# A change to a kernel

A Trainium2 kernel in raw Bass. Each change is traced through the code before it is run; then its result is given, and at the end why.

## The inputs

From the reference program:

~~~python
D_MODEL = 1024
BATCH = 1
SEQ = 256
DEPTH = 2
A_HEADS = 4
A_HEAD_DIM = 128
D_A = A_HEADS * A_HEAD_DIM
CHUNK = 128
B_GROUPS = 4
D_B = D_MODEL - D_A
B_CONV = 3
D_IN_AB = 2 * D_A + 3 * D_B
D_RNN = D_MODEL
LRU_HEADS = 8
LRU_HEAD_DIM = D_RNN // LRU_HEADS
C_CONV = 4
LRU_C = 8.0
N_GROUPS = 4
EXPERTS_PER_GROUP = 8
N_EXPERTS = N_GROUPS * EXPERTS_PER_GROUP
TOP_K = 2
D_EXPERT = 512
MOE_BLOCK = 128
N_EVEN = (DEPTH + 1) // 2
N_ODD = DEPTH // 2
EPS = 1e-6
POOL_WINDOWS = (2, 4, 8, 16)
POOL_GROUPS = len(POOL_WINDOWS)
POOL_GROUP_DIM = D_MODEL // 8
POOL_DIM = POOL_GROUPS * POOL_GROUP_DIM
POOL_WMAX = max(POOL_WINDOWS)
HEAD_DIM = 64
N_Q_HEADS = D_MODEL // 128
N_KV_HEADS = 2
GQA_GROUP = N_Q_HEADS // N_KV_HEADS
ATTN_DIM = N_Q_HEADS * HEAD_DIM
KV_DIM = N_KV_HEADS * HEAD_DIM
WINDOW = 128
BLOCK = 128
ROPE_THETA = 500000.0
ROT_DIM = HEAD_DIM // 4
N_BRANCHES = 2
IN_DIM = POOL_DIM + ATTN_DIM + 2 * KV_DIM + N_BRANCHES * D_MODEL
D_FF = 2816
def setup_inputs(seed=0):
    out = dict(first_inputs(seed))
    for name, value in second_inputs(seed + 1).items():
        if name != "x":
            out[name + "_2"] = value
    return out
def setup_inputs(seed=0):
    import zlib
    import numpy as np
    out = dict(_drawn_inputs(seed))
    spreads = {}
    factors = {'c_b_a': 8.0,
     'c_b_x': 5.849,
     'moe_b_rg': 4.089,
     'q_norm_2': 8.0,
     'k_norm_2': 8.0,
     'sinks_2': 46.118}
    for name, (base, spread) in spreads.items():
        noise = np.random.default_rng([zlib.crc32(name.encode()), seed]).standard_normal(out[name].shape)
        drawn = base * np.exp(spread * noise) if base else spread * noise
        out[name] = __import__('jax').numpy.asarray(drawn.astype(out[name].dtype))
    for name, factor in factors.items():
        out[name] = (out[name] * factor).astype(out[name].dtype)
    return out
~~~

## The kernel

This version passes the check below. Parts that the changes do not touch are left out, as marked.

~~~python
import numpy as np
import concourse.bass as bass
from concourse import mybir
from concourse.alu_op_type import AluOpType as ALU
F32 = mybir.dt.float32
I32 = mybir.dt.int32
BF16 = mybir.dt.bfloat16
F32R = mybir.dt.float32r
ACTF = mybir.ActivationFunctionType
X = mybir.AxisListType.X
P = 128
D = 1024
KD = D // P
# ... lines 14 to 18 left out
N_GROUPS, PER_GROUP = 4, 8
N_EXP = N_GROUPS * PER_GROUP
D_EXP = 512
FE = D_EXP // P
CAP = 32
QUAD = P // CAP
QUADS = N_EXP // QUAD
D_FF = 2816
GF = 2
N_GRP = D_FF // P // GF
HD = 64
N_Q, N_KV = 8, 2
# ... lines 31 to 36 left out
RING = 6
CHUNK = 256
RING_F = KD * CHUNK
EXP_F = KD * D_EXP
WORK_F = 8320
SCRATCH_F = 10080
def constant_table():
    i = np.arange(P)
    parts = [("ident", np.eye(P)), ("ones", np.ones((P, P))), ("mean", np.full((P, P), 1.0 / D))]
    parts.append(("causal", (i[None, :] <= i[:, None]) * 1.0))
    parts.append(("before", (i[:, None] < i[None, :]) * 1.0))
    parts.append(("eps", np.full((P, 1), EPS)))
    parts.append(("iota", np.tile(np.arange(CAP, dtype=np.float64), (P, 1))))
    parts.append(("rank_g", np.tile(N_GROUPS - np.arange(N_GROUPS), (P, 1))))
    parts.append(("rank_e", np.tile(N_EXP - np.arange(N_EXP), (P, 1))))
# ... lines 52 to 54 left out
    for name, v in (("cos", np.cos(ang)), ("sin", np.sin(ang))):
        parts.append((name, v.reshape(TT, P, HALF_ROT).transpose(1, 0, 2).reshape(P, TT * HALF_ROT)))
    cnt = np.stack([1.0 / np.minimum(np.arange(EDGE) + 1, w) for w in WINDOWS])
    parts.append(("rcount", np.tile(cnt.reshape(1, -1), (P, 1))))
    q, k = i[:, None], np.arange(2 * P)[None, :]
    diff = q + P - k
    parts.append(("band", np.where((diff >= 0) & (diff < P), 0.0, NEG)))
    where, at = {}, 0
    for name, v in parts:
        where[name] = (at, v.shape[1])
        at += v.shape[1]
    return where, np.concatenate([v for _, v in parts], axis=1).astype(np.float32)
def small_layout():
# ... lines 68 to 73 left out
    where, at = {}, 0
    for name, n in cols:
        where[name] = (at, n)
        at += n
    return where, at
def dense_chunks():
# ... lines 80 to 88 left out
        return lambda f: f(n, l)[:, c0:c0 + 512].reshape(2, 4, HD, 512).swapaxes(1, 2).reshape(P, -1)
    chunks = []
    chunks += [(("ab", j), cols("ab_w_in", 0, c * CHUNK), True) for j, c in enumerate((2, 3, 6, 7, 8, 9, 4, 5, 0, 1))]
    chunks += [(("ab", 10 + c), cols("ab_w_out", 0, c * CHUNK), True) for c in range(4)]
    chunks += [(("lru", c), cols("c_w_in", 0, (4 + c) * CHUNK), True) for c in range(4)]
    chunks += [(("lru", n), heads_of(n, 0), False) for n in ("c_w_a", "c_w_x")]
    chunks += [(("lru", 4 + c), cols("c_w_in", 0, c * CHUNK), True) for c in range(4)]
    chunks += [(("lru", 8 + c), cols("c_w_out", 0, c * CHUNK), True) for c in range(4)]
    ffn_order = [("g", 0), ("u", 0), ("g", 1), ("u", 1)]
    for n in range(N_GRP):
        ffn_order += [("d", n)] + ([("g", n + 2), ("u", n + 2)] if n + 2 < N_GRP else [])
    for l in range(2):
        for s, w in ((f"f1{l}", "w_ffn1"), (f"m{l}", None), (f"f2{l}", "w_ffn2")):
            if w:
                for kind, g in ffn_order:
                    piece = rows(w + "_down_2", l, g) if kind == "d" else cols(w + "_gu_2", l, g * CHUNK + (D_FF if kind == "u" else 0))
                    chunks.append(((s, kind, g), piece, True))
                continue
            chunks += [((s, j), cols("w_in_2", l, c * CHUNK), True) for j, c in enumerate([2, 3, 4, 0, 1] + list(range(5, 13)))]
            chunks.append(((s, "pool_w"), heads_of("pool_w_2", l), False))
            chunks += [((s, "wp", c), cols("w_pool_branch_2", l, c * 512, 512), False) for c in range(2)]
            chunks += [((s, "wa", c), attn_rows("w_attn_branch_2", l, c * 512), False) for c in range(2)]
            chunks += [((s, 13 + c), cols("w_out_2", l, c * CHUNK), True) for c in range(4)]
    return chunks
class Signal:
    def __init__(self, nc, name, known, step=1):
        self.sem, self.step, self.n = nc.alloc_semaphore(name), step, 0
        self.name, self.known, self.at = name, known.get(name), {}
    def up(self, *event):
        self.n += self.step
        self.at[event] = self.n
        return self.sem
    def value(self, event):
        return self.step if self.known is None else self.known[event]
class Waiting:
    def __init__(self, e):
        self.e, self.seen = e, {}
    def wait_ge(self, signal, *event):
        value = signal.value(event)
        if self.seen.get(signal.name, 0) < value:
            self.seen[signal.name] = value
            self.e.wait_ge(signal.sem, value)
def build(nc, a, out, known):
    G, V, S, TE = nc.gpsimd, nc.vector, nc.scalar, nc.tensor
    PE, ACT, DVE, POOL, SP = (Waiting(e) for e in (nc.tensor, nc.scalar, nc.vector, nc.gpsimd, nc.sync))
    mm = nc.tensor.matmul
    signals = []
    def signal(name, step=1):
        s = Signal(nc, name, known, step)
        signals.append(s)
        return s
    products = signal("products")
    rounded = signal("rounded")
    acted = signal("acted")
    remainder = signal("remainder")
    vec = signal("vec")
    pooled = signal("pooled")
    x_loaded, consts_loaded, small_loaded = (signal(n, 16) for n in ("x_loaded", "consts_loaded", "small_loaded"))
# ... lines 147 to 152 stand in the diff
    n_const = sum(n for _, n in cw.values())
    base = (nc.sbuf_base + 63) // 64 * 64
    top = [base]
    def place(name, n, dt=F32, at=None):
        if at is None:
            at = top[0]
            top[0] += (4 * n + 63) // 64 * 64
        return nc.alloc_sbuf_tensor_at(name, [P, n], dt, offset=at)[:, :], at
    def k_view(ap, n):
        return ap.rearrange("p (k n) -> p k n", n=n)
    consts, _ = place("consts", n_const)
    small, _ = place("small", n_small)
    xflat, _ = place("xT", KD * T)
    hflat, _ = place("hT", KD * T)
    xT, hT = k_view(xflat, T), k_view(hflat, T)
    work, work_at = place("work", WORK_F)
    rinv, _ = place("rinv", T + 8)
    root_inverse, rinv, of_token = rinv, rinv[:, 0:T], rinv[:, T:T + TT]
    both = [place(n, KD)[0] for n in ("gain_both", "gain_squared")]
    most_tokens, _ = place("most_tokens", 2, I32)
    zeros, _ = place("zeros", 256, F32)
    zeros = nc.alloc_sbuf_tensor_at("zeros16", [P, 512], BF16, offset=_)[:, :]
    probe, _ = place("probe", 1)
    w_route = [k_view(place(f"routers{l}", KD * (N_GROUPS + N_EXP))[0], N_GROUPS + N_EXP) for l in range(2)]
    dense, dense_at = place("dense_ring", RING * RING_F)
    dense_ring = [dense[:, s * RING_F:(s + 1) * RING_F] for s in range(RING)]
    ring3, ring3_at = place("expert_ring_a", 3 * EXP_F)
    lent, lent_at = place("expert_ring_b", 3 * EXP_F)
    assert top[0] <= nc.sbuf_top
    expert_ring = [m[:, s * EXP_F:(s + 1) * EXP_F] for m in (ring3, lent) for s in range(3)]
    extra = [dense[:, s * EXP_F:(s + 1) * EXP_F] for s in range(3)]
    w_halves = [[place(f"w_{h}{i}", RING_F, F32R, lent_at + 4 * (2 * i + j) * RING_F)[0]
                 for j, h in enumerate(("hi", "lo"))] for i in range(2)]
    h_halves = [k_view(place(f"h_{h}", KD * T, F32R, lent_at + 4 * (4 + j) * RING_F)[0], T)
                for j, h in enumerate(("hi", "lo"))]
    hid_halves = [[place(f"hid_{h}{i}", GF * T, F32R, ring3_at + 4 * (2 * i + j) * GF * T)[0]
                   for j, h in enumerate(("hi", "lo"))] for i in range(2)]
    scratch, _ = place("scratch", SCRATCH_F, F32, ring3_at + 16 * GF * T)
    ps = nc.alloc_psum_tensor("ps", [P, 8, 512], F32)
    bank = [ps[:, b, :] for b in range(8)]
    again_done = {(l, tag): (nc.alloc_semaphore(f"pe_{tag}{l}"), nc.alloc_semaphore(f"act_{tag}{l}"),
                             nc.alloc_semaphore(f"dve_{tag}{l}"),
                             [nc.alloc_semaphore(f"matrix{s}_{tag}{l}") for s in range(RING)],
                             nc.alloc_semaphore(f"shift_{tag}{l}"))
                  for l in range(2) for tag in ("more", "rest")}
    turns = nc.alloc_semaphore("turns")
    def C(name):
        return consts[:, cw[name][0]:cw[name][0] + cw[name][1]]
    def small_of(name, at=0, n=None):
        c0, width = sw[name]
        return small[:, c0 + at:c0 + at + (width - at if n is None else n)]
    def view(m, at, n, w=T):
        return m[:, at:at + n * w].rearrange("p (k t) -> p k t", k=n)
    PAD_B = 2
    x_tok = view(work, 0, TT, D)
    ab_y, ab_cen = view(work, 0, KD), view(work, 0, TT, D_A)
    v_tok_ab = view(work, 2048, TT, D_A)
# ... lines 210 to 216 left out
    at = [0]
    def wk(n, m=work):
        at[0] += n
        return m[:, at[0] - n:at[0]]
# ... lines 221 to 223 left out
    silu_g, hid, hidT = ([wk(2 * P) for _ in range(2)] for _ in range(3))
    pick, pick_g, spread = wk(TT * P), wk(TT * P), wk(T)
    lg = k_view(wk(TT * (N_GROUPS + N_EXP)), N_GROUPS + N_EXP)
    posm, gates, chosen, tmp_e, one1 = (k_view(wk(TT * N_EXP), N_EXP) for _ in range(5))
    gmx, goh = k_view(wk(TT * 8), 8), k_view(wk(TT * N_GROUPS), N_GROUPS)
    assert at[0] <= WORK_F
# ... lines 230 to 238 left out
    at[0] = 0
# ... lines 240 to 247 left out
    assert at[0] <= SCRATCH_F
    at[0] = 0
# ... lines 250 to 252 left out
    poolT, poolY, oT = (k_view(wk(4 * T), T) for _ in range(3))
    v_tok = k_view(wk(TT * P), P)
    small_q = wk(2 * TT * U + 64 + 4 * TT * U * HALF_ROT)
    assert at[0] <= NORM_F
    y_halves = [k_view(place(f"y_{h}", KD * T, F32R, work_at + 4 * j * KD * T)[0], T) for j, h in enumerate(("hi", "lo"))]
    ms = small_q[:, 0:TT * U].rearrange("p (a u) -> p a u", a=TT)
    stat = small_q[:, TT * U:TT * U + 64]
    rt = [small_q[:, 104 + i * TT * U * HALF_ROT:104 + (i + 1) * TT * U * HALF_ROT].rearrange(
        "p (a u c) -> p a u c", a=TT, u=U) for i in range(4)]
    o_tok = view(work, 0, TT, D)
    chunks = dense_chunks()
    order = [key for key, _, _ in chunks]
    place_of = {key: n % RING for n, key in enumerate(order)}
    halved = [key for key, _, split in chunks if split]
    turn = {key: n for n, key in enumerate(halved)}
    splits = set(halved)
    def slot(key):
        return dense_ring[place_of[key]]
    def tile_of(ap, key, f):
        if key[1] == "d":
            return ap[:, f * D:(f + 1) * D]
        return k_view(ap, CHUNK)[:, :, f * P:(f + 1) * P]
    def half_of(key, f, j):
        ap = w_halves[turn[key] % 2][j][:, f * D:(f + 1) * D]
        return ap if key[1] == "d" else k_view(ap, P)
    def weights(key):
        return [w.rearrange("p (f j n) -> p f j n", f=2, n=P) for w in w_halves[turn[key] % 2]]
    STAGES = ["ab", "moe0", "lru", "moe1", "f10", "m0", "f20", "f11", "m1", "f21"]
    LATER = STAGES[4:]
    before = dict(zip(STAGES, ["in"] + STAGES))
    GAIN = {"ab": small_of("norm_mix_g", 0, KD), "moe0": small_of("norm_ffn_g", 0, KD),
            "lru": small_of("norm_mix_g", KD, KD), "moe1": small_of("norm_ffn_g", KD, KD)}
    for l in range(2):
        GAIN[f"f1{l}"] = small_of("ln_ffn1_2", l * KD, KD)
        GAIN[f"m{l}"] = small_of("ln_mix_2", l * KD, KD)
        GAIN[f"f2{l}"] = small_of("ln_ffn2_2", l * KD, KD)
    GAIN["f10"] = both[0]
    FINAL = small_of("norm_final_g")
    def after_of(s):
        return STAGES[STAGES.index(s) + 1] if s != STAGES[-1] else None
    halves_free = {"ab": None, "lru": None, "f10": None,
                   "m0": (("f10", "u", N_GRP - 1), 1), "f20": (("m0", 12), 1), "f11": (("f20", "u", N_GRP - 1), 1),
                   "m1": (("f11", "u", N_GRP - 1), 1), "f21": (("m1", 12), 1)}
    hT_free = {"ab": None, "moe0": (remainder, "h", "ab", KD - 1), "lru": (products, "h_tok", "moe0", 3),
               "moe1": (vec, "bx", 3), "f10": (products, "h_tok", "moe1", 3)}
    def x_event(s, q):
        p = before[s]
        if p == "in":
            return (acted if q % 2 == 0 else vec), "x", p, q
        return (vec, "mx", int(p[3]), QUADS - 1, q) if p.startswith("moe") else (vec, "x", p, q)
    def over_tiles(row):
        return row.unsqueeze(1).to_broadcast([P, 2, T])
    def seq(ins, *event):
        ins.then_inc(vec.up(*event), 1)
        DVE.e.wait_ge(vec.sem, vec.n)
        DVE.seen[vec.name] = vec.n
    def pool_seq(ins, *event):
        ins.then_inc(pooled.up(*event), 1)
        POOL.e.wait_ge(pooled.sem, pooled.n)
    def pair(ap, q):
        return ap[:, 2 * q:2 * q + 2, :]
    def two(b):
# ... lines 315 to 320 stand in the diff
        taken = [("a", i) for i in range(3)] + x3 + [("b", i) for i in range(3)]
        for n in range(N_MATRIX):
            if len(taken) == N_MATRIX:
                break
            if taken[n] not in spare or len(taken) <= N_MATRIX - 9:
                taken.append(taken[n])
        last, after = {}, []
        for n, where in enumerate(taken):
            after.append(last.get(where))
            last[where] = n
        return taken, after, last
    PLACES = [places(l) for l in range(2)]
    def matrix_event(l, pr, s):
        ring, i = PLACES[l][0][pr * RING + s]
        at = {"a": 0, "b": 3, "x": 6}[ring] + i
        return (expert_ring + extra)[at], (matrix_loaded + extra_loaded)[at]
    FURTHER = [expert_ring[0:3] + expert_ring[4:6] + [extra[EXTRA[l][1][0] // 2]] for l in range(2)]
    def read_by(l, n):
        pr, s = divmod(n, RING)
        return ("gu", l, pr, s // 2) if s < 4 else ("down", l, pr)
    def last_of(l, *where):
        return read_by(l, PLACES[l][2][where])
    def pe_program(_):
        emptied = [()] * 8
        def claim(b, *by):
            if emptied[b]:
                PE.wait_ge(*emptied[b])
            emptied[b] = by
        def triple(o, w, x, start, stop, **kw):
            mm(o, w[0], x[0], start=start, stop=False, **kw)
            mm(o, w[0], x[1], start=False, stop=False, **kw)
            return mm(o, w[1], x[0], start=False, stop=stop, **kw)
        def mean(s, q):
            if q == 0:
                claim(0, acted, "rms", s)
            PE.wait_ge(acted, "sq", s, q)
            for k in (2 * q, 2 * q + 1):
                ins = mm(bank[0][:, 0:T], C("mean"), hT[:, k, :], start=k == 0, stop=k == KD - 1)
            if q == 3:
                ins.then_inc(products.up("ms", s), 1)
        def square_mean(s, b):
            claim(b, acted, "rms", s)
            PE.wait_ge(pooled, "ss", s)
            mm(bank[b][:, 0:T], C("mean"), square_sum[:, 0:T], start=True, stop=False)
            ins = mm(bank[b][:, 0:T], C("mean"), square_sum[:, T:2 * T], start=False, stop=True)
            if s[0] == "m":
                for tt in range(TT):
                    for j in range(2):
                        ins = mm(bank[b][:, T + tt:T + tt + 1], square_sum[:, j * T + tt * P:j * T + (tt + 1) * P],
                                 C("mean")[:, 0:1], start=j == 0, stop=j == 1)
            if s == "f10":
                PE.wait_ge(vec, "final_sum")
                ins = mm(bank[b][:, T:2 * T], C("mean"), final_sum, start=True, stop=True)
            ins.then_inc(products.up("ms", s), 1)
        def tile_products(key, b, ready, x=h_halves, ks=range(KD)):
            w = weights(key)
            for f in range(2):
                PE.wait_ge(remainder, key, f)
                for n, k in enumerate(ks):
# ... lines 380 to 395 left out
        def project(s, first, ready, ks=range(KD), x=h_halves):
            after = after_of(s)
            for j in range(4):
                claim(1 + j, vec, "x", s, j)
                tile_products((s, first + j), 1 + j, ready, x, ks=ks)
# ... lines 401 to 416 left out
        def ab():
# ... lines 418 to 439 left out
            project("ab", 10, lambda k: (remainder, "y", k // 2), ks=(4, 5, 6, 7, 0, 1, 2, 3))
# ... lines 441 to 444 left out
                claim(1 + j, acted, "xr", j)
                tile_products(("lru", j), 1 + j, h_of("lru"))
            claim(4, acted, "gelu", 0)
            tile_products(("lru", 4), 4, h_of("lru"))
            wa, wx = (k_view(slot(("lru", n))[:, 0:KD * P], P) for n in ("c_w_a", "c_w_x"))
            for n in ("c_w_a", "c_w_x"):
                PE.wait_ge(dense_loaded[place_of["lru", n]], "lru", n)
            for g in range(4):
                for m in range(2):
                    b = (2 * g + m) % 4
                    claim(b, acted, "tanh", g, m)
                    for f in range(2):
                        h = 2 * g + f
                        PE.wait_ge(vec, "xr", h)
                        ins = mm(bank[b][:, f * T:(f + 1) * T], (wa, wx)[m][:, h, :], lru_xr[:, h, :], start=True, stop=True)
                    ins.then_inc(products.up("gate", g, m), 1)
            for j in range(1, 4):
                claim(4 + j, acted, "gelu", j)
                tile_products(("lru", 4 + j), 4 + j, h_of("lru"))
            project("lru", 8, lambda k: (remainder, "gy", k // 2))
        def moe(l):
            s = f"moe{l}"
            wr, n = w_route[l], N_GROUPS + N_EXP
            PE.wait_ge(routers_loaded, "routers")
            claim(6, vec, "lg", l)
            for tt in range(TT):
                for k in range(KD):
                    PE.wait_ge(vec, "h", s, k)
                    ins = mm(bank[6][:, tt * n:(tt + 1) * n], hT[:, k, tt * P:(tt + 1) * P], wr[:, k, :],
                             start=k == 0, stop=k == KD - 1)
            ins.then_inc(products.up("route", l), 1)
            for b in range(4):
                claim(1 + b, acted, "h_tok", l, b)
                for j in range(4):
                    i = 4 * b + j
                    ins = TE.transpose(bank[1 + b][:, j * P:(j + 1) * P],
                                       hT[:, i % KD, (i // KD) * P:(i // KD + 1) * P], C("ident"))
                ins.then_inc(products.up("h_tok", s, b), 1)
            PE.wait_ge(vec, "chosen", l)
            claim(7, vec, "flag", l)
            b7 = bank[7]
            mm(b7[:, 0:N_EXP], C("before"), chosen[:, 0, :], start=True, stop=True)
            mm(b7[:, N_EXP:2 * N_EXP], C("ones"), chosen[:, 0, :], start=True, stop=False)
            mm(b7[:, N_EXP:2 * N_EXP], C("before"), chosen[:, 1, :], start=False, stop=True)
            mm(b7[:, 2 * N_EXP:3 * N_EXP], C("ones"), chosen[:, 0, :], start=True, stop=False)
            mm(b7[:, 2 * N_EXP:3 * N_EXP], C("ones"), chosen[:, 1, :], start=False, stop=True).then_inc(
                products.up("ranked", l), 1)
            PE.wait_ge(acted, "h_tok", l, 3)
            for qd in range(QUADS):
                quad(l, qd)
                if qd == 0:
                    PE.wait_ge(vec, "flag", l)
                    most = TE.value_load(most_tokens[0:1, l:l + 1], min_val=0, max_val=T)
            again(l, most)
        def gather(b):
            for k in range(4 * b, 4 * b + 4):
                for tt in range(TT):
# ... lines 502 to 510 stand in the diff
                        c = (2 * x + hf) * CAP
                        ins = mm(bank[2 + pr][c:c + CAP, m * half:(m + 1) * half],
# ... lines 513 to 521 stand in the diff
                        r0 = (2 * pr + x) * CAP
                        ins = mm(bank[6 + n][r0:r0 + CAP, :], hidT[pr][:, c:c + CAP],
                                 w[:, f, n * 512:(n + 1) * 512], start=f == 0, stop=f == FE - 1)
            return ins
        def transposes(b, src):
            for q in range(2):
                ins = TE.transpose(bank[b][:, q * P:(q + 1) * P], src[:, q * P:(q + 1) * P], C("ident"))
            return ins
        def combine(b, q):
            for j in range(2):
                ins = mm(bank[b][:, j * T:(j + 1) * T], y_slots[:, (2 * q + j) * P:(2 * q + j + 1) * P], spread,
                         start=True, stop=True)
            return ins
        def quad(l, qd):
            PE.wait_ge(vec, "pick", l, qd)
            claim(0, acted, "xs", l, qd)
            gather(0).then_inc(products.up("gather", l, qd, 0), 1)
            claim(1, vec, "xs", l, qd)
            gather(1).then_inc(products.up("gather", l, qd, 1), 1)
            claim(5, acted, "spread", l, qd)
            transposes(5, pick_g).then_inc(products.up("pickT", l, qd), 1)
            PE.wait_ge(acted, "xs", l, qd)
            PE.wait_ge(vec, "xs", l, qd)
            for pr in range(2):
                claim(2 + pr, vec, "hid", l, qd, pr)
                for m in range(2):
                    matrix = []
                    for x in range(2):
# ... lines 550 to 555 stand in the diff
                transposes(4, hid[pr]).then_inc(products.up("hidT", l, qd, pr), 1)
                PE.wait_ge(vec, "hidT", l, qd, pr)
# ... lines 558 to 563 stand in the diff
                    PE.wait_ge(event, l, 2 * qd + pr, 4 + x)
                    matrix.append(where)
                down_pair(pr, matrix).then_inc(products.up("down", l, 2 * qd + pr), 1)
            PE.wait_ge(acted, "y", l, qd)
            PE.wait_ge(vec, "y", l, qd)
            PE.wait_ge(acted, "spread", l, qd)
# ... lines 570 to 575 stand in the diff
                further(l, "more", 1)
                with TE.If(most > 2 * CAP):
                    further(l, "rest", T // CAP - 2)
        def further(l, tag, passes):
            fp, fa, fv, fm, _ = again_done[l, tag]
            with TE.Fori(0, passes) as p:
                with TE.Fori(0, QUADS) as g:
                    it = p * QUADS + g
                    TE.wait_ge(fv, it * 14 + 4)
                    gather(0).then_inc(fp, 1)
                    gather(1).then_inc(fp, 1)
                    transposes(5, pick_g).then_inc(fp, 1)
                    TE.wait_ge(fa, it * 5 + 1)
                    TE.wait_ge(fv, it * 14 + 5)
                    for pr in range(2):
                        for s in range(RING):
                            TE.wait_ge(fm[s], it * 32 + 16 + 16 * pr)
                        gate_up(pr, 0, FURTHER[l][0:2])
                        gate_up(pr, 1, FURTHER[l][2:4]).then_inc(fp, 1)
                        TE.wait_ge(fv, it * 14 + 6 + 2 * pr)
                        transposes(4, hid[pr]).then_inc(fp, 1)
                        TE.wait_ge(fv, it * 14 + 7 + 2 * pr)
                        down_pair(pr, FURTHER[l][4:6]).then_inc(fp, 1)
                    TE.wait_ge(fa, it * 5 + 5)
                    TE.wait_ge(fv, it * 14 + 10)
                    for q, b in enumerate((5, 0, 1, 4)):
                        ins = combine(b, q)
                    ins.then_inc(fp, 1)
                    TE.wait_ge(fv, it * 14 + 14)
        def ffn(s):
            def gate_up_of(g):
                claim(2 * (g % 2), vec, "gate", s, g)
                tile_products((s, "g", g), 2 * (g % 2), h_of(s))
                if g == 0:
                    square_mean(s, 3)
                claim(2 * (g % 2) + 1, vec, "up", s, g)
                tile_products((s, "u", g), 2 * (g % 2) + 1, h_of(s))
            def down(g):
                key, x = (s, "d", g), hid_halves[g % 2]
                w = weights(key)
                PE.wait_ge(remainder, "hid", s, g)
                last = g == N_GRP - 1
                steps = [(f, k) for f in range(GF) for k in range(KD)]
                if last:
                    steps = [(f, k) for q in range(4) for f in range(GF) for k in (2 * q, 2 * q + 1)]
                    PE.wait_ge(remainder, key, 1)
                for n, (f, k) in enumerate(steps):
                    PE.wait_ge(remainder, key, f)
                    ins = triple(bank[4 + k // 2][:, (k % 2) * T:(k % 2 + 1) * T], [v[:, f, k, :] for v in w],
                                 [h[:, f * T:(f + 1) * T] for h in x], False, False, skip_group_check=True)
                    if last and n % 4 == 3:
                        ins.then_inc(products.up(key, "q", n // 4), 1)
                        if n // 4 and s == "f21":
                            leave(n // 4 - 1)
                    elif not last and k == KD - 1:
                        ins.then_inc(products.up(key, f), 1)
                if last and s == "f21":
# ... lines 633 to 638 left out
            for g in range(1, N_GRP):
                gate_up_of(g)
                down(g - 1)
            down(N_GRP - 1)
        def mix(l):
            s = f"m{l}"
            for j in range(13):
# ... lines 646 to 664 left out
                if j == 8:
# ... lines 666 to 668 left out
                    for i in range(4):
                        for g in range(2):
                            r = slice(g * HD, (g + 1) * HD)
# ... lines 672 to 752 left out
    def act_program(_):
# ... lines 754 to 812 left out
        def ab():
# ... lines 814 to 821 left out
            for j in range(8):
# ... lines 823 to 828 left out
                elif j == 4:
# ... lines 830 to 833 left out
                elif kind == 3:
# ... lines 835 to 908 left out
        def moe(l):
# ... lines 910 to 919 left out
            for qd in range(QUADS):
# ... lines 921 to 927 left out
        def quad(l, qd):
            ACT.wait_ge(products, "gather", l, qd, 0)
            if qd:
                ACT.wait_ge(products, "gu", l, 2 * qd - 1, 1)
# ... lines 932 to 936 left out
            for pr in range(2):
                ACT.wait_ge(products, "gu", l, 2 * qd + pr, 1)
# ... lines 939 to 941 left out
            if qd == QUADS - 1:
                hi(("f10", "g", 0) if l else ("lru", 0))
            ACT.wait_ge(products, "down", l, 2 * qd + 1)
            S.copy(y_slots[:, 0:512], bank[6]).then_inc(acted.up("y", l, qd), 1)
        def again(l, most):
            with S.If(most > CAP):
                S.wait_ge(vec.sem, vec.value(("mx", l, QUADS - 1, 3)))
# ... lines 949 to 951 left out
        def further(l, tag, passes):
            fp, fa, fv, _, _ = again_done[l, tag]
            with S.Fori(0, passes) as p:
                with S.Fori(0, QUADS) as g:
                    it = p * QUADS + g
# ... lines 957 to 1011 left out
        def mix(l):
            s = f"m{l}"
            hi((s, 1))
            for j in range(13):
# ... lines 1016 to 1021 left out
                if j < 3:
                    ACT.wait_ge(products, (s, j), 1)
                    for tt in range(TT):
                        src = bank[b][:, tt * CHUNK:(tt + 1) * CHUNK]
                        if j < 2:
                            dst = qk[:, tt, 0:N_Q, :].rearrange("p (i g) c -> p i g c", g=2)[:, :, j, :]
                            ins = S.activation(dst, src.rearrange("p (i c) -> p i c", i=4), ACTF.Copy, scale=of_token[:, tt:tt + 1])
# ... lines 1029 to 1033 left out
                elif j >= 5:
# ... lines 1035 to 1082 left out
    def dve_program(_):
# ... lines 1084 to 1088 left out
        def lo_pair(event, halves, src, q):
            DVE.wait_ge(rounded, *event)
            V.tensor_tensor(pair(halves[1], q), pair(src, q), pair(halves[0], q).bitcast(F32),
                            ALU.subtract).then_inc(remainder.up(*event), 1)
# ... lines 1093 to 1152 left out
        def ab():
# ... lines 1154 to 1159 left out
            for j in range(8):
# ... lines 1161 to 1171 left out
                elif kind == 2:
# ... lines 1173 to 1255 left out
        def first_max(dst, values, rank, m, mx, mi):
            seq(V.tensor_reduce(mx, values, X, ALU.max))
            seq(V.tensor_tensor(dst, values, bc(mx, m), ALU.is_equal))
            seq(V.tensor_tensor(dst, dst, rank.unsqueeze(1).to_broadcast([P, TT, m]), ALU.mult))
            seq(V.tensor_reduce(mi, dst, X, ALU.max))
            seq(V.tensor_tensor(dst, dst, bc(mi, m), ALU.is_equal))
# ... lines 1262 to 1300 left out
        def moe(l):
            norm(f"moe{l}", False)
            route(l)
            for qd in range(QUADS):
# ... lines 1305 to 1322 left out
        def quad(l, qd):
            if qd:
                DVE.wait_ge(products, "pickT", l, qd - 1)
            es = slice(qd * QUAD, (qd + 1) * QUAD)
# ... lines 1327 to 1333 left out
            if qd:
                DVE.wait_ge(products, "gu", l, 2 * qd - 1, 1)
            V.tensor_copy(xs[:, 4:8, :].rearrange("p k c -> p (k c)"), bank[1]).then_inc(vec.up("xs", l, qd), 1)
            for pr in range(2):
# ... lines 1338 to 1342 left out
                if qd:
                    DVE.wait_ge(products, "down", l, 2 * (qd - 1) + pr)
                V.tensor_copy(hidT[pr], bank[4][:, 0:2 * P]).then_inc(vec.up("hidT", l, qd, pr), 1)
            if qd == QUADS - 1:
                lo(("f10", "g", 0) if l else ("lru", 0))
            DVE.wait_ge(products, "down", l, 2 * qd + 1)
# ... lines 1349 to 1356 left out
        def again(l, most):
            with V.If(most > CAP):
                V.wait_ge(vec.sem, vec.value(("mx", l, QUADS - 1, 3)))
# ... lines 1360 to 1362 left out
        def further(l, tag, passes):
            fp, fa, fv, _, shift = again_done[l, tag]
            with V.Fori(0, passes) as p:
# ... lines 1366 to 1368 left out
                with V.Fori(0, QUADS) as g:
                    it = p * QUADS + g
# ... lines 1371 to 1520 left out
        def merge(s, br, i):
# ... lines 1522 to 1524 left out
            dst = merged[:, k0:k0 + 2, :] if br == 0 else sig[:, 8 + k0:8 + k0 + 2, :]
            seq(V.scalar_tensor_tensor(dst, sig[:, br * 8 + k0:br * 8 + k0 + 2, :], 1.0, two(bank[b]), ALU.add, ALU.mult),
                "merge", s, br, i)
            if br == 1:
                m = merged[:, k0:k0 + 2, :]
                V.tensor_tensor(m, m, dst, ALU.add).then_inc(vec.up("merged", s, i), 1)
                lo_pair(("merged", s, i), y_halves, merged, i)
        def mix(l):
# ... lines 1533 to 1535 left out
            for j in range(13):
# ... lines 1537 to 1540 left out
                elif 3 <= j < 5:
# ... lines 1542 to 1546 left out
                elif j >= 5:
# ... lines 1548 to 1553 left out
                elif 8 <= j < 11:
                    next(past, None)
                elif j >= 11:
# ... lines 1557 to 1580 left out
            ffn(f"f1{l}")
            mix(l)
            ffn(f"f2{l}")
    def pool_program(_):
        def sums(s):
            q = [hflat[:, i * 2 * T:(i + 1) * 2 * T] for i in range(4)]
            POOL.wait_ge(acted, "sq", s, 1)
            if s != "f10":
                POOL.wait_ge(products, "ms", before[s])
            pool_seq(G.tensor_tensor(square_sum, q[0], q[1], ALU.add))
            for i in (2, 3):
                POOL.wait_ge(acted, "sq", s, i)
                pool_seq(G.tensor_tensor(square_sum, square_sum, q[i], ALU.add), *(("ss", s) if i == 3 else ()))
        def pools(s):
            if s == "m1":
                POOL.wait_ge(vec, "merged", "m0", 3)
            for buf in (uT, s2, s4):
                ins = G.memset(buf[:, :, 0:EDGE], 0.0)
            pool_seq(ins, "edges", s)
            POOL.wait_ge(vec, "u", s, 4)
            src, dst = uT, s2
            for n, w in enumerate(WINDOWS):
                sh = w // 2
                pool_seq(G.tensor_tensor(dst[:, n:, EDGE:L], src[:, n:, EDGE:L], src[:, n:, EDGE - sh:L - sh], ALU.add))
                G.tensor_scalar(poolT[:, n, EDGE:], dst[:, n, 2 * EDGE:L], 1.0 / w, None, ALU.mult)
                pool_seq(G.tensor_tensor(poolT[:, n, 0:EDGE], dst[:, n, EDGE:2 * EDGE],
                                         C("rcount")[:, n * EDGE:(n + 1) * EDGE], ALU.mult))
                pool_seq(G.tensor_tensor(poolT[:, n, :], poolT[:, n, :], uT[:, n, EDGE:L], ALU.subtract),
                         *(("pool", s) if n == 3 else ()))
                src, dst = dst, (s4 if dst is s2 else s2)
        for s in LATER:
            sums(s)
            if s[0] == "m":
                pools(s)
    def sp_program(_):
        sync = nc.sync
        def load(dst, src, s):
            sync.dma_start(dst, src).then_inc(s.up(), 16)
        def dense_load(n):
            key = order[n]
            if n >= RING:
                old = order[n - RING]
                if old in splits:
                    SP.wait_ge(remainder, old, 1)
                elif old[0] == "lru":
                    SP.wait_ge(products, "gate", 3, 1)
                elif old[1] == "pool_w":
                    SP.wait_ge(products, "poolY", old[0])
                else:
                    SP.wait_ge(products, "branch", old[0], 0 if old[1] == "wp" else 1, 2 * old[2] + 1)
            s = dense_loaded[n % RING]
            s.n += 16
            sync.dma_start(dense_ring[n % RING], a["dense"][n]).then_inc(s.sem, 16)
            s.at[key] = s.n
        def matrix_source(l, pr, s):
            e, m = 2 * pr + s % 2 + l * N_EXP, s // 2
            return a[("moe_w_gate", "moe_w_up", "moe_w_down")[m]][e]
# ... lines 1638 to 1649 stand in the diff
                s = dense_loaded[n % RING]
                s.n += 16
                sync.dma_start(dense_ring[n % RING], a["dense"][n]).then_inc(s.sem, 16)
                s.at[order[n]] = s.n
        def again(l, most):
            with sync.If(most > CAP):
                sync.wait_ge(vec.sem, vec.value(("mx", l, QUADS - 1, 3)))
                further(l, "more", 1)
                with sync.If(most > 2 * CAP):
                    further(l, "rest", T // CAP - 2)
        def further(l, tag, passes):
            fp, fa, fv, fm, _ = again_done[l, tag]
            def source(e, m):
                w = a[("moe_w_gate", "moe_w_up", "moe_w_down")[m]]
                return w[bass.ds(e + l * N_EXP, 1), :, :].rearrange("o p f -> p (o f)")
            with sync.Fori(0, passes) as p:
                with sync.Fori(0, QUADS) as g:
                    it = p * QUADS + g
                    for pr in range(2):
                        for s in range(RING):
                            if pr:
                                sync.wait_ge(fp, it * 10 + (4 if s < 4 else 6))
                                sync.sem_inc(turns, 1)
                            sync.dma_start(FURTHER[l][s], source(g * QUAD + 2 * pr + s % 2, s // 2)).then_inc(fm[s], 16)
                    sync.wait_ge(fv, it * 14 + 14)
                    sync.sem_inc(turns, 1)
        load(x_tok, a["x"].rearrange("(a p) d -> p a d", p=P), x_loaded)
        load(consts, a["consts"], consts_loaded)
        load(small, a["small"], small_loaded)
        for l in range(2):
            for dst, n in ((w_route[l][:, :, 0:N_GROUPS], "moe_w_rg"), (w_route[l][:, :, N_GROUPS:], "moe_w_re")):
                sync.dma_start(dst, a[n][l].rearrange("(k p) n -> p k n", p=P)).then_inc(routers_loaded.up("routers"), 16)
        done = RING
        for n in range(RING):
            dense_load(n)
        load(ws_rows, a["a_ws"].rearrange("h t s -> t h s"), ws_loaded)
        experts(0, 0, 3)
        for l in range(2):
            last = order.index(("ab", 13) if l == 0 else ("lru", 11)) + 1
            for n in range(done, last):
                dense_load(n)
            done = last
            for i, both in enumerate(EXTRA[l]):
                for d in both:
                    SP.wait_ge(remainder, [k for k in order[:last] if place_of[k] == d][-1], 1)
                experts(l, 3 + i, 4 + i)
            SP.wait_ge(products, ("ab", 13) if l == 0 else ("lru", 11), 1)
            experts(l, 6, N_MATRIX)
            next_chunks(l, done, done + 2)
            SP.wait_ge(vec, "flag", l)
            again(l, sync.value_load(most_tokens[0:1, l:l + 1], min_val=0, max_val=T))
            next_chunks(l, done + 2, done + RING)
            done += RING
            if l == 0:
                for i in range(3):
                    SP.wait_ge(products, *last_of(0, "a", i))
                experts(1, 0, 3)
        for n in range(done, len(chunks)):
            dense_load(n)
        for half in range(2):
            SP.wait_ge(acted, "o", 2 * half)
            SP.wait_ge(vec, "o", 2 * half + 1)
            d = slice(half * D // 2, (half + 1) * D // 2)
            sync.dma_start(out.rearrange("(a p) d -> p a d", p=P)[:, :, d], o_tok[:, :, d]).then_inc(stored.up(half), 16)
        SP.wait_ge(stored, 1)
# ... lines 1715 to 1720 left out
    return {s.name: s.at for s in signals}
WEIGHTS = ["a_ws", "moe_w_rg", "moe_w_re", "moe_w_gate", "moe_w_up", "moe_w_down"]
def lay_out(inputs):
# ... lines 1724 to 1726 left out
    parts = [col(f(n)) for n in ("norm_mix_g", "norm_ffn_g", "norm_final_g", "b_conv_w", "c_conv_w", "c_conv_b",
                                 "c_b_a", "c_b_x", "c_lambda", "ln_ffn1_2", "ln_mix_2", "ln_ffn2_2", "pool_scale_2")]
    moe_b = np.concatenate([f("moe_b_rg"), f("moe_b_re")], axis=1)
    parts += [row(v) for v in (f("a_ln_g"), f("a_ws_b"), moe_b, f("q_norm_2"), f("k_norm_2"), f("sinks_2"))]
    small = np.ascontiguousarray(np.concatenate(parts, axis=1))
    arrays = {"x": f("x").reshape(T, D), "consts": constant_table()[1], "small": small}
    for n in WEIGHTS:
# ... lines 1734 to 1736 left out
        elif n.startswith(("moe_w_gate", "moe_w_up", "moe_w_down")):
            v = v.reshape(2 * N_EXP, -1, P, v.shape[-1]).swapaxes(1, 2).reshape(2 * N_EXP, P, EXP_F)
# ... lines 1739 to 1741 left out
    for i, (_, layout, _) in enumerate(chunks):
# ... lines 1743 to 1746 left out
def make(arrays, new_core):
    values = {}
    for _ in range(2):
# ... lines 1750 to 1762 left out
~~~

## The check

Each version is built for the chip and then run in the instruction-level simulator with its race detector on. The run must end, and the outputs must be finite and agree with the reference within bounds. A version can fail by a data race, a semaphore race, a deadlock, NaN or inf, wrong values, a read of memory that it has not written, or a refusal by the build. The simulator fills memory that was never written with NaN and refuses most reads of bytes that still belong to an earlier tile.

## Change 1, to the kernel above

~~~diff
--- before.py
+++ after.py
@@ -147,6 +147,7 @@
     routers_loaded, ws_loaded, stored = (signal(n, 16) for n in ("routers_loaded", "ws_loaded", "stored"))
     dense_loaded = [signal(f"dense{s}_loaded", 16) for s in range(RING)]
     matrix_loaded = [signal(f"matrix{s}_loaded", 16) for s in range(RING)]
+    tail_loaded = [[signal(f"tail{x}{f}_loaded", 16) for f in range(4)] for x in range(2)]
     extra_loaded = [signal(f"extra{s}_loaded", 16) for s in range(3)]
     cw, _ = constant_table()
     sw, n_small = small_layout()
@@ -315,6 +316,7 @@
         return b.rearrange("p (f t) -> p f t", f=2)
     EXTRA = [((2, 3), (4, 5), (0, 1)), ((4, 5), (0, 1), (2, 3))]
     N_MATRIX = 2 * QUADS * RING
+    LAST_PAIR = 2 * QUADS - 1
     def places(l):
         x3 = [("x", pair_of[0] // 2) for pair_of in EXTRA[l]]
         spare = [("b", 0), ("b", 2), x3[0]]
@@ -502,9 +504,9 @@
                     ins = mm(bank[b][:, (k % 4) * P:(k % 4 + 1) * P], h_tok[:, tt * D + k * P:tt * D + (k + 1) * P],
                              pick[:, tt * P:(tt + 1) * P], start=tt == 0, stop=tt == TT - 1)
             return ins
-        def gate_up(pr, m, matrix):
+        def gate_up(pr, m, matrix, ks=range(KD)):
             half = D_EXP // 2
-            for k in range(KD):
+            for k in ks:
                 for x in range(2):
                     w = k_view(matrix[x], D_EXP)
                     for hf in range(2):
@@ -513,9 +515,9 @@
                                  xs[:, k, (2 * pr + x) * CAP:(2 * pr + x + 1) * CAP],
                                  w[:, k, hf * half:(hf + 1) * half], start=k == 0, stop=k == KD - 1)
             return ins
-        def down_pair(pr, matrix):
+        def down_pair(pr, matrix, fs=range(FE)):
             for n in range(2):
-                for f in range(FE):
+                for f in fs:
                     for x in range(2):
                         w = k_view(matrix[x], D)
                         c = (f % 2) * P + x * 2 * CAP + (f // 2) * CAP
@@ -550,6 +552,10 @@
                         where, event = matrix_event(l, 2 * qd + pr, 2 * m + x)
                         PE.wait_ge(event, l, 2 * qd + pr, 2 * m + x)
                         matrix.append(where)
+                    if 2 * qd + pr + m == 0:
+                        gate_up(pr, m, matrix, range(KD // 2)).then_inc(products.up("gu", l, 0, 0, "half"), 1)
+                        gate_up(pr, m, matrix, range(KD // 2, KD)).then_inc(products.up("gu", l, 0, 0), 1)
+                        continue
                     gate_up(pr, m, matrix).then_inc(products.up("gu", l, 2 * qd + pr, m), 1)
                 PE.wait_ge(vec, "hid", l, qd, pr)
                 claim(4, vec, "hidT", l, qd, pr)
@@ -558,6 +564,9 @@
                 if pr == 0:
                     claim(6, acted, "y", l, qd)
                     claim(7, vec, "y", l, qd)
+                if 2 * qd + pr == LAST_PAIR:
+                    last_down(l, pr)
+                    continue
                 matrix = []
                 for x in range(2):
                     where, event = matrix_event(l, 2 * qd + pr, 4 + x)
@@ -570,6 +579,13 @@
             for q, b in enumerate((5, 0, 1, 4)):
                 claim(b, vec, "mx", l, qd, q)
                 combine(b, q).then_inc(products.up("comb", l, qd, q), 1)
+        def last_down(l, pr):
+            matrix = [matrix_event(l, LAST_PAIR, 4 + x) for x in range(2)]
+            for f in range(FE):
+                for x in range(2):
+                    PE.wait_ge(tail_loaded[x][f], l)
+                ins = down_pair(pr, [where for where, _ in matrix], [f])
+            ins.then_inc(products.up("down", l, LAST_PAIR), 1)
         def again(l, most):
             with TE.If(most > CAP):
                 TE.wait_ge(vec.sem, vec.value(("mx", l, QUADS - 1, 3)))
@@ -1638,12 +1654,30 @@
         def matrix(l, pr, s):
             dst, event = matrix_event(l, pr, s)
             sync.dma_start(dst, matrix_source(l, pr, s)).then_inc(event.up(l, pr, s), 16)
+        def piece(l, n, i, parts):
+            pr, s = divmod(n, RING)
+            dst, event = matrix_event(l, pr, s)
+            c = slice(i * EXP_F // parts, (i + 1) * EXP_F // parts)
+            said = tail_loaded[s - 4][i].up(l) if parts == FE else event.up(l, pr, s, *(() if i == parts - 1 else (i,)))
+            sync.dma_start(dst[:, c], matrix_source(l, pr, s)[:, c]).then_inc(said, 16)
         def experts(l, first, last):
             for n in range(first, last):
                 old = PLACES[l][1][n]
-                if old is not None:
-                    SP.wait_ge(products, *read_by(l, old))
-                matrix(l, n // RING, n % RING)
+                if old == 0:
+                    for i in range(2):
+                        SP.wait_ge(products, "gu", l, 0, 0, *(() if i else ("half",)))
+                        for m in (n, n + 1):
+                            piece(l, m, i, 2)
+                elif n == N_MATRIX - 2:
+                    for m in (n, n + 1):
+                        SP.wait_ge(products, *read_by(l, PLACES[l][1][m]))
+                    for f in range(FE):
+                        for m in (n, n + 1):
+                            piece(l, m, f, FE)
+                elif old != 1 and n != N_MATRIX - 1:
+                    if old is not None:
+                        SP.wait_ge(products, *read_by(l, old))
+                    matrix(l, n // RING, n % RING)
         def next_chunks(l, first, last):
             for n in range(first, last):
                 SP.wait_ge(products, *last_of(l, "x", n % RING // 2))
~~~

### Trace

1. The hunks.
 - `tail_loaded`: eight new signals with step 16, indexed [x][f].
 - `LAST_PAIR = 2 * QUADS - 1`: QUAD = 4 and QUADS = 8, so 15; N_MATRIX = 96.
 - `gate_up(..., ks)`: a subset of k; bank 2+pr, `xs`, ring slots.
 - `down_pair(..., fs)`: a subset of f; banks 6 and 7, `hidT`.
 - `quad`: the first gate product is split in two, with the new event `("gu", l, 0, 0, "half")`.
 - `quad` and `last_down`: pair 15 waits on the tail signals and runs f outermost.
 - `piece` and `experts`: two reloads are split in half, and the last two matrices are split in four.

2. Which matrices take the new paths? `taken` starts with nine places: a0 a1 a2, three x, b0 b1 b2. While its length is at most 87 every place is repeated, so indices 0..87 follow n % 9. Then n=79 (b1) gives index 88; n=80 (b2) is spare and skipped; n=81..83 give 89=a0, 90=a1, 91=a2; n=84 is spare x; n=85, 86 give 92, 93; n=87 is b0, skipped; n=88 gives 94=b1; n=89 gives 95=a0. So `after[9]`=0, `after[10]`=1, `after[94]`=88 and `after[95]`=89.

3. Is every index loaded exactly once? For n=0..8 `old` is None, which is neither 0 nor 1, so `matrix` runs without a wait as before. At n=9 the branch loads 9 and 10. At n=10, `old != 1` is false, so nothing is issued. From 11 to 93 the plain path runs. At 94 the branch loads 94 and 95, and `n != N_MATRIX - 1` skips 95. Both special pairs fall inside `experts(l, 6, N_MATRIX)`, so neither is cut by a range end. `after` is built per l, so l=1 behaves alike.

4. Do the half loads overwrite weights still being read? Old matrices 0 and 1 are the two gate matrices of pair 0, both read by `gate_up(0, 0)`. Their view is `k_view(matrix[x], D_EXP)`, so k=0..3 is columns 0..2047 and k=4..7 is 2048..4095. `piece(l, m, 0, 2)` writes columns 0..2047 after "half", whose increment sits on the last matmul of k=3, x=1, hf=1. The Trainium skill's page "TensorE: Matmul & The Clock Gate" states that matmuls start and complete in program order, so that increment covers every earlier read of both slots. The second half waits for `("gu", l, 0, 0)`, on the last matmul of k=7. The concurrent reads and writes are disjoint columns.

5. Does a reader see both halves? n=9 is pair 1, s=3; n=10 is pair 1, s=4. The first piece records `(l, 1, 3, 0)` and the second `(l, 1, 3)`, each after +16. PE waits `PE.wait_ge(event, l, 2 * qd + pr, 2 * m + x)`, with key (l, 1, 3) for the up matrix: at l=0, 16 from matrix 0 plus 32, that is 48. For s=4, `PE.wait_ge(event, l, 2 * qd + pr, 4 + x)` has the same form on a1's signal. Two transfers share a semaphore here, which "DMA: Bandwidth & Descriptors" warns about for intermediate values. But the wait is for the total of everything issued, so both must be complete. The older value, 16, was waited for by PE before the gate product whose "half" event releases the first piece. The next user of a0, n=18, waits for `read_by(l, 9)` = ("gu", l, 1, 1), later than PE's wait at 48; for a1, n=19 waits for ("down", l, 1). No wait can be met by a stray mixture.

6. Does splitting the gate product change the accumulation? `start=k == 0` and `stop=k == KD - 1` use the absolute k: the first call has one start, the second has the stop. No matmul lies between the calls, and the four 32-partition quadrants of bank 2 hold the four (x, hf) groups as before. The flags are equivalent. `continue` stays in the m loop, so m=1 follows and then the hid wait.

7. Does f outermost break the down accumulation? For pair 15, pr=1, the rows are r0 = 64 and 96 in banks 6 and 7. Order: f=0 starts (6,64), (6,96), (7,64), (7,96); f=1 and f=2 add; f=3 stops. By the PSUM page a start clears one bank in the quadrants written. These four groups lie in four different bank × quadrant regions, so no start clears another group's bits, and pair 14's rows 0..63 are untouched. Banks 6 and 7 were claimed at qd=7, pr=0, before the `continue`.

8. Are the tail pieces the right bytes? parts=4 equals FE=4, so `tail_loaded[s - 4][i]` has s=4 or 5, x=0 or 1. Columns are i*1024..(i+1)*1024. `k_view(matrix[x], D)` puts f at those same columns, and `lay_out` stores chunks of 128 rows in that order, so source and destination agree. `last_down` waits on both x for f before `down_pair(..., [f])`, so each read has its own completed load. The half split, parts=2, never takes the tail branch.

9. Do tail writes hit live data? Before the pieces SP waits for `read_by` of 88 and 89, both ("down", l, 14), the last readers of b1 and a0. Other tenants of b1 are `w_halves[1]`. The early `hi` in the last quad uses ("lru", 0), turn 14, or ("f10","g",0), turn 26; both are even, hence b0, whose last matrix 87 was read by pair 14. The later l=1 load into a0 waits `last_of(0, "a", 0)` = ("down", 0, 15), which `last_down` still raises after its last f.

10. Can it hang? "half" needs matrices 0 and 1, already loaded. The tail needs down 14, which needs 88 and 89, issued before. Pair 15's gate and up matrices are 90..93, issued earlier too. The old events (l, 15, 4) and (l, 15, 5) no longer exist; the printed waits that would name them are bypassed by `continue`. Tail values are 16 at l=0 and 32 at l=1. The l=1 increments come only after ("down", 1, 14), long after PE's wait at 16, so neither wait is ambiguous.

11. Names and resources. Events are recorded as tuples: `.up(l)` gives (l,) and the wait looks up (l,). The two-pass `known` dictionary includes the new signals through `signal`. Printed semaphores: 27 signals, 40 in `again_done`, `turns`, and 8 new make 76, against the 256 on the core, of which some are reserved. No memory is added. The pieces are 2-D slices of 128 partitions with contiguous runs, legal for the SP queue. `further` calls both helpers with default ranges, as before. The closing lines 1715 to 1720 are left out; nothing is inferred from them.

12. Weighing: nothing found fails. The riskiest access is the first half load into a0 and a1 while PE still reads their upper columns. It is closed by `gate_up(pr, m, matrix, range(KD // 2)).then_inc(products.up("gu", l, 0, 0, "half"), 1)` together with the column slice in `piece`. The forecast is a pass, with the remaining doubt in unseen lines.

Verdict before the run: it passes the check (chance of passing: 92 in 100).

### Result

The version passed the check. It also gave the right result on a Trainium2 chip.

## Why change 1 passed

A near version failed with a semaphore race:

~~~text
SemaphoreRace: PE (I-2570) waits for semaphore $122 matrix4_loaded >= 176, which can be met by SP (I-20325) (incremented it to 176) and also by SP (I-20331) (incremented it to 224): on hardware the wait may pass after either.
~~~

From that version to this one:

~~~diff
--- before.py
+++ after.py
@@ -148,4 +148,5 @@
     dense_loaded = [signal(f"dense{s}_loaded", 16) for s in range(RING)]
     matrix_loaded = [signal(f"matrix{s}_loaded", 16) for s in range(RING)]
+    tail_loaded = [[signal(f"tail{x}{f}_loaded", 16) for f in range(4)] for x in range(2)]
     extra_loaded = [signal(f"extra{s}_loaded", 16) for s in range(3)]
     cw, _ = constant_table()
@@ -583,5 +584,5 @@
             for f in range(FE):
                 for x in range(2):
-                    PE.wait_ge(matrix[x][1], l, LAST_PAIR, 4 + x, f)
+                    PE.wait_ge(tail_loaded[x][f], l)
                 ins = down_pair(pr, [where for where, _ in matrix], [f])
             ins.then_inc(products.up("down", l, LAST_PAIR), 1)
@@ -1658,7 +1659,6 @@
             dst, event = matrix_event(l, pr, s)
             c = slice(i * EXP_F // parts, (i + 1) * EXP_F // parts)
-            sync.dma_start(dst[:, c], matrix_source(l, pr, s)[:, c]).then_inc(event.up(l, pr, s, i), 16)
-            if i == parts - 1:
-                event.at[l, pr, s] = event.n
+            said = tail_loaded[s - 4][i].up(l) if parts == FE else event.up(l, pr, s, *(() if i == parts - 1 else (i,)))
+            sync.dma_start(dst[:, c], matrix_source(l, pr, s)[:, c]).then_inc(said, 16)
         def experts(l, first, last):
             for n in range(first, last):
~~~

The easiest place to break is the last two down matrices, which arrive in four pieces each with all pieces in flight together, while PE starts on each f as soon as both matrices' pieces for it land. `PE.wait_ge(tail_loaded[x][f], l)` and `tail_loaded[s - 4][i].up(l)` keep this right: each piece has its own signal, raised once per layer.

The near version raised the slot's signal for every piece and had PE wait for `matrix[x][1], l, LAST_PAIR, 4 + x, f`. The slot `("b", 1)` is `matrix4_loaded`. At l=0 it takes ten loads before index 94, so 160; its pieces go to 176, 192, 208 and 224. The message names the 176 wait and the increments to 176 and 224. The ids I-20325 and I-20331 are six apart, which fits pieces alternating between two matrices.

The rule comes from the message and from the DMA page: a DMA's engines finish independently, so a later transfer's increments can fill the count that an earlier one should complete.

The halved loads of matrices 9 and 10 still share a signal. PE waits only for the total (48 on a0 at l=0), which needs both halves.

The near version was not run on a chip; by that page it could read stale weights there.

The trace in hindsight. The forecast was right. Step 8 decided it: `last_down` waits on both x for f, so "each read has its own completed load". Step 10 adds that the tail values, 16 and 32, are not ambiguous across layers, and step 5 applies the shared-semaphore warning to the halves.

Step 12 ranked the first half load into a0 and a1 as riskiest; the near version broke in the tail instead, which the trace had also closed. Recounted and right: `after[94]`=88, `after[95]`=89, 76 printed semaphores. Step 8 leans on partly printed `lay_out`, and step 9 on the unprinted body of `hi`; step 11 leaves the closing lines open. The simulator pass settles those doubts for the simulator; the chip run reported a right result.

To carry over. When one load is cut into pieces that are in flight together and consumed piece by piece, check that each piece waited for has its own semaphore; a shared one serves only a wait for which every increment it does not count is ordered after the wait or after the increments it counts.
